# Hand-over of the transposed value-row banks: a separate scratch word for each copy that releases a bank

A Trainium2 kernel in raw Bass, reviewed for correctness before it was run.

## The reference

~~~python
import jax, jax.numpy as jnp
from jax import lax
import numpy as np
D_MODEL = 1024
BATCH = 1
SEQ = 256
DEPTH = 2
DEC_BATCH = 8
DEC_SEQ = 1
PAST_LEN = 2048
PAGE_SIZE = 128
POOL_WIDTH = D_MODEL // 2
POOL_WINDOWS = (2, 4, 8, 16)
POOL_GROUPS = len(POOL_WINDOWS)
POOL_GROUP_DIM = POOL_WIDTH // POOL_GROUPS
POOL_BUF = max(POOL_WINDOWS) - 1
RET_HEADS = 8
RET_HEAD_DIM = 64
RET_WIDTH = RET_HEADS * RET_HEAD_DIM
RET_CHUNK = 128
ROPE_THETA = 10000.0
MIX_WIDTH = POOL_WIDTH + RET_WIDTH
IN_WIDTH = POOL_WIDTH + 4 * RET_WIDTH
D_FF = 2816
N_EXPERTS = 8
TOP_K = 2
D_FF_EXPERT = 1408
N_DENSE = (DEPTH + 1) // 2
N_MOE = DEPTH // 2
PLE_DIM = 256
NORM_EPS = 1e-6
kernel_name = "hymba_pool_retention_moe_step"
def rmsnorm(x, g):
    xf = x.astype(jnp.float32)
    y = xf * lax.rsqrt(jnp.mean(xf * xf, axis=-1, keepdims=True) + NORM_EPS)
    return (y * g.astype(jnp.float32)).astype(x.dtype)
def rope(x, pos):
    half = RET_HEAD_DIM // 2
    inv = ROPE_THETA ** (-jnp.arange(half, dtype=jnp.float32) / half)
    ang = pos.astype(jnp.float32)[:, None] * inv[None, :]
    cos = jnp.cos(ang)[None, :, None, :]
    sin = jnp.sin(ang)[None, :, None, :]
    xf = x.astype(jnp.float32)
    x1, x2 = xf[..., :half], xf[..., half:]
    return jnp.concatenate([x1 * cos - x2 * sin, x1 * sin + x2 * cos], axis=-1)
def pool_mixer(u, buf, pos0, w_pool, scale):
    B, L, _ = u.shape
    xp = jnp.concatenate([buf.astype(u.dtype), u], axis=1)
    c = jnp.cumsum(xp.astype(jnp.float32), axis=1)
    c = jnp.pad(c, ((0, 0), (1, 0), (0, 0)))
    end = c[:, POOL_BUF + 1:POOL_BUF + 1 + L]
    pos = pos0 + jnp.arange(L)
    means = []
    for g, w in enumerate(POOL_WINDOWS):
        sl = slice(g * POOL_GROUP_DIM, (g + 1) * POOL_GROUP_DIM)
        s = end[:, :, sl] - c[:, POOL_BUF + 1 - w:POOL_BUF + 1 - w + L, sl]
        cnt = jnp.minimum(pos + 1, w).astype(jnp.float32)[None, :, None]
        means.append(s / cnt)
    mean = jnp.concatenate(means, axis=-1)
    d = (mean - u.astype(jnp.float32)).reshape(B, L, POOL_GROUPS, POOL_GROUP_DIM)
    y = jnp.einsum('blgc,gcd->blgd', d, w_pool.astype(jnp.float32)).reshape(B, L, POOL_WIDTH)
    y = y * scale.astype(jnp.float32)
    return y, xp[:, -POOL_BUF:]
def retention(q, k, v, S0):
    B, L, H, D = q.shape
    C = RET_CHUNK if L % RET_CHUNK == 0 else L
    n = L // C
    log_g = jnp.log1p(-jnp.power(2.0, -5.0 - jnp.arange(H, dtype=jnp.float32)))
    idx = jnp.arange(C, dtype=jnp.float32)
    rel = idx[:, None] - idx[None, :]
    dmask = jnp.where(rel >= 0, jnp.exp(log_g[:, None, None] * jnp.maximum(rel, 0.0)), 0.0)
    xi = jnp.exp(log_g[None, :] * (idx[:, None] + 1.0))
    zeta = jnp.exp(log_g[None, :] * (C - 1.0 - idx)[:, None])
    g_c = jnp.exp(log_g * C)
    def to_chunks(t):
        return t.reshape(B, n, C, H, D).swapaxes(0, 1)
    def step(S, qkv):
        qc, kc, vc = qkv
        sc = jnp.einsum('bnhd,bmhd->bhnm', qc, kc) * dmask[None]
        inner = jnp.einsum('bhnm,bmhe->bnhe', sc, vc)
        cross = jnp.einsum('bnhd,bhde->bnhe', qc, S) * xi[None, :, :, None]
        S = S * g_c[None, :, None, None] + jnp.einsum('bmhd,bmhe->bhde', kc * zeta[None, :, :, None], vc)
        return S, inner + cross
    S, o = lax.scan(step, S0.astype(jnp.float32), (to_chunks(q), to_chunks(k), to_chunks(v)))
    return o.swapaxes(0, 1).reshape(B, L, H, D), S
def mixer(hn, buf, S, pos0, w_in, w_pool, pool_scale, w_o):
    B, L, _ = hn.shape
    z = jnp.einsum('bld,de->ble', hn, w_in)
    u = z[..., :POOL_WIDTH]
    q, k, v, g = jnp.split(z[..., POOL_WIDTH:], 4, axis=-1)
    pos = pos0 + jnp.arange(L)
    q = rope(q.reshape(B, L, RET_HEADS, RET_HEAD_DIM), pos)
    k = rope(k.reshape(B, L, RET_HEADS, RET_HEAD_DIM), pos) * (RET_HEAD_DIM ** -0.5)
    v = v.reshape(B, L, RET_HEADS, RET_HEAD_DIM).astype(jnp.float32)
    o, S_new = retention(q, k, v, S)
    mu = jnp.mean(o, axis=-1, keepdims=True)
    var = jnp.mean(jnp.square(o - mu), axis=-1, keepdims=True)
    o = ((o - mu) * lax.rsqrt(var + NORM_EPS)).reshape(B, L, RET_WIDTH)
    o = o * jax.nn.silu(g.astype(jnp.float32))
    pool_out, buf_new = pool_mixer(u, buf, pos0, w_pool, pool_scale)
    mix = jnp.concatenate([pool_out, o], axis=-1).astype(hn.dtype)
    return jnp.einsum('ble,ed->bld', mix, w_o), buf_new, S_new.astype(S.dtype)
def swiglu(x, wg, wu, wd):
    h = jax.nn.silu(jnp.einsum('bld,df->blf', x, wg)) * jnp.einsum('bld,df->blf', x, wu)
    return jnp.einsum('blf,fd->bld', h, wd)
def moe(x, w_router, wg, wu, wd):
    logits = jnp.einsum('bld,de->ble', x.astype(jnp.float32), w_router.astype(jnp.float32))
    vals, idx = lax.top_k(logits, TOP_K)
    wts = jax.nn.softmax(vals, axis=-1)
    gates = jnp.sum(jax.nn.one_hot(idx, N_EXPERTS, dtype=jnp.float32) * wts[..., None], axis=-2)
    y = jnp.zeros(x.shape, jnp.float32)
    for e in range(N_EXPERTS):
        y = y + gates[..., e:e + 1] * swiglu(x, wg[e], wu[e], wd[e]).astype(jnp.float32)
    return y.astype(x.dtype)
def layer(i, h, p_l, buf, S, pos0, norm1, w_in, w_pool, pool_scale, w_o, norm2,
          ffn_w_gate, ffn_w_up, ffn_w_down, moe_router, moe_w_gate, moe_w_up, moe_w_down,
          w_ple, w_ple_gate):
    mix, buf_new, S_new = mixer(rmsnorm(h, norm1[i]), buf, S, pos0, w_in[i], w_pool[i], pool_scale[i], w_o[i])
    h = h + mix
    hn = rmsnorm(h, norm2[i])
    j = i // 2
    if i % 2 == 0:
        f = swiglu(hn, ffn_w_gate[j], ffn_w_up[j], ffn_w_down[j])
    else:
        f = moe(hn, moe_router[j], moe_w_gate[j], moe_w_up[j], moe_w_down[j])
    h = h + f
    gate = jax.nn.sigmoid(jnp.einsum('bld,de->ble', h, w_ple_gate[i]).astype(jnp.float32))
    e = jnp.einsum('blp,pd->bld', p_l, w_ple[i]).astype(jnp.float32)
    h = h + (gate * e).astype(h.dtype)
    return h, buf_new, S_new
def setup_inputs(seed: int = 0) -> dict:
    key = jax.random.key(seed)
    ks = jax.random.split(key, 24)
    f32 = jnp.float32
    nrm = lambda k, s, sc: jax.random.normal(k, s, f32) * sc
    return {
        "x_prompt": nrm(ks[0], (BATCH, SEQ, D_MODEL), 1.0),
        "x_sample": nrm(ks[1], (DEC_BATCH, DEC_SEQ, D_MODEL), 1.0),
        "state_pool": nrm(ks[2], (DEPTH, DEC_BATCH, POOL_BUF, POOL_WIDTH), 1.0),
        "state_ret": nrm(ks[3], (DEPTH, DEC_BATCH, RET_HEADS, RET_HEAD_DIM, RET_HEAD_DIM), 0.5),
        "p_prompt": nrm(ks[4], (DEPTH, BATCH, SEQ, PLE_DIM), 1.0),
        "p_sample": nrm(ks[5], (DEPTH, DEC_BATCH, DEC_SEQ, PLE_DIM), 1.0),
        "norm1": 1.0 + nrm(ks[6], (DEPTH, D_MODEL), 0.05),
        "w_in": nrm(ks[7], (DEPTH, D_MODEL, IN_WIDTH), D_MODEL ** -0.5),
        "w_pool": nrm(ks[8], (DEPTH, POOL_GROUPS, POOL_GROUP_DIM, POOL_GROUP_DIM), POOL_GROUP_DIM ** -0.5),
        "pool_scale": 1.0 + nrm(ks[9], (DEPTH, POOL_WIDTH), 0.1),
        "w_o": nrm(ks[10], (DEPTH, MIX_WIDTH, D_MODEL), MIX_WIDTH ** -0.5),
        "norm2": 1.0 + nrm(ks[11], (DEPTH, D_MODEL), 0.05),
        "ffn_w_gate": nrm(ks[12], (N_DENSE, D_MODEL, D_FF), D_MODEL ** -0.5),
        "ffn_w_up": nrm(ks[13], (N_DENSE, D_MODEL, D_FF), D_MODEL ** -0.5),
        "ffn_w_down": nrm(ks[14], (N_DENSE, D_FF, D_MODEL), D_FF ** -0.5),
        "moe_router": nrm(ks[15], (N_MOE, D_MODEL, N_EXPERTS), D_MODEL ** -0.5),
        "moe_w_gate": nrm(ks[16], (N_MOE, N_EXPERTS, D_MODEL, D_FF_EXPERT), D_MODEL ** -0.5),
        "moe_w_up": nrm(ks[17], (N_MOE, N_EXPERTS, D_MODEL, D_FF_EXPERT), D_MODEL ** -0.5),
        "moe_w_down": nrm(ks[18], (N_MOE, N_EXPERTS, D_FF_EXPERT, D_MODEL), D_FF_EXPERT ** -0.5),
        "w_ple": nrm(ks[19], (DEPTH, PLE_DIM, D_MODEL), PLE_DIM ** -0.5),
        "w_ple_gate": nrm(ks[20], (DEPTH, D_MODEL, D_MODEL), D_MODEL ** -0.5),
        "final_norm": 1.0 + nrm(ks[21], (D_MODEL,), 0.05),
    }
def reference(x_prompt, x_sample, state_pool, state_ret, p_prompt, p_sample, norm1, w_in, w_pool,
              pool_scale, w_o, norm2, ffn_w_gate, ffn_w_up, ffn_w_down, moe_router, moe_w_gate,
              moe_w_up, moe_w_down, w_ple, w_ple_gate, final_norm):
    hp, hs = x_prompt, x_sample
    Bp = x_prompt.shape[0]
    pool_p, ret_p, pool_s, ret_s = [], [], [], []
    for i in range(DEPTH):
        buf0 = jnp.zeros((Bp, POOL_BUF, POOL_WIDTH), x_prompt.dtype)
        S0 = jnp.zeros((Bp, RET_HEADS, RET_HEAD_DIM, RET_HEAD_DIM), x_prompt.dtype)
        hp, bp, sp = layer(i, hp, p_prompt[i], buf0, S0, 0, norm1, w_in, w_pool, pool_scale, w_o, norm2,
                           ffn_w_gate, ffn_w_up, ffn_w_down, moe_router, moe_w_gate, moe_w_up, moe_w_down,
                           w_ple, w_ple_gate)
        hs, bs, ss = layer(i, hs, p_sample[i], state_pool[i], state_ret[i], PAST_LEN, norm1, w_in, w_pool,
                           pool_scale, w_o, norm2, ffn_w_gate, ffn_w_up, ffn_w_down, moe_router, moe_w_gate,
                           moe_w_up, moe_w_down, w_ple, w_ple_gate)
        pool_p.append(bp); ret_p.append(sp); pool_s.append(bs); ret_s.append(ss)
    y_prompt = rmsnorm(hp, final_norm)
    y_sample = rmsnorm(hs, final_norm)
    return (y_prompt, y_sample, jnp.stack(pool_p), jnp.stack(ret_p), jnp.stack(pool_s), jnp.stack(ret_s))
_drawn_inputs = setup_inputs
def setup_inputs(seed=0):
    import zlib
    import numpy as np
    out = dict(_drawn_inputs(seed))
    spreads = {}
    factors = {}
    for name, (base, spread) in spreads.items():
        noise = np.random.default_rng([zlib.crc32(name.encode()), seed]).standard_normal(out[name].shape)
        drawn = base * np.exp(spread * noise) if base else spread * noise
        out[name] = __import__('jax').numpy.asarray(drawn.astype(out[name].dtype))
    for name, factor in factors.items():
        out[name] = (out[name] * factor).astype(out[name].dtype)
    return out
~~~

## The kernel before

This version failed with a data race:

~~~text
RaceCondition: Single-core race (core 0)
WRITE(given_85) without proper synchronization with prior op WRITE(given_85) which is DVE instruction #41, but this WRITE is only synchronized with DVE instructions through #34.
Prior Instruction I-9132 : DVE TensorCopy wait:S[rows_copied]>=1 out=[dt.float32@given_85_set:[[1, 1], [1, 1]]] in=[dt.float32@bank5_set:[[512, 1], [1, 1]]]  update:S[side_free]++1
Current Instruction I-9135 : DVE TensorCopy wait:S[rows_copied]>=2 out=[dt.float32@given_85_set:[[1, 1], [1, 1]]] in=[dt.float32@bank6_set:[[512, 1], [1, 1]]]  update:S[side_free]++1
~~~

Parts that the change does not touch are left out, as marked.

~~~python
from contextlib import ExitStack
import numpy as np
import concourse.bass as bass
from concourse import mybir
F32 = mybir.dt.float32
F32R = mybir.dt.float32r
I32 = mybir.dt.int32
ALU = mybir.AluOpType
ACT = mybir.ActivationFunctionType
AX_X = mybir.AxisListType.X
P = 128
D = 1024
DC = D // P
NP = 256
NS = 8
T = NP + NS
DEPTH = 2
POOL_W = 512
PC = POOL_W // P
WINDOWS = (2, 4, 8, 16)
BUF = 15
HEADS, HD = 8, 64
RC = 512 // P
FF = 2816
NE = 8
FE = 1408
PLE = 256
EPS = 1e-6
PAST = 2048
CAP = 96
CH = 128
STEPS = ((0, 512), (512, 512), (1024, 384))
PAD = 16
LANE = 32
UNIT = 2048
AHEAD = 2
LOW_COLS, HIGH_COLS = 17408, 7168
LANDINGS = 16
LOOK = 5632
CONST = {}
# ... lines 41 to 47 left out
NCONST = _at
FIRST_CONST = P + 1
# ... lines 50 to 102 left out
Z_ORDER = ((512, "q"), (1024, "k"), (1536, "v"), (0, "u"), (2048, "g"))
W_IN = [("w_in", 0, DC, at + 256 * j, 256) for at, _ in Z_ORDER for j in range(2)]
W_O = [("w_o", 0, DC, 256 * j, 256) for j in range(4)]
PLEU = [("w_ple", 0, 2, 0, D)] + [("w_ple_gate", 0, DC, 256 * j, 256) for j in range(4)]
EC = FE // P
GROUPS = (EC + 1) // 2
# ... lines 109 to 120 left out
PART, PART_CHUNKS, PART_FULL = part_units()
PART_UNITS = len(PART)
STEP_UNITS, STEP_CHUNKS, STEP_FULL = 2 * PART_UNITS, 2 * PART_CHUNKS, 2 * PART_FULL
assert FF == 2 * FE
GU_UNITS = 2 * DC
DOWN = EC
PHASES = [("gu", 0)]
# ... lines 128 to 130 left out
MOE_AT, MOE_COLS = {}, []
# ... lines 132 to 134 left out
FF_UNITS = (STEP_UNITS, len(MOE_COLS))
PLE_FULL = DC - 1 + 4
U_MIX, A_MIX, F_MIX = [0], [0], [0]
U_WO, U_FF, U_PLE, A_WO, A_FF, A_PLE, F_FF = [], [], [], [], [], [], []
for _l in range(DEPTH):
    U_WO.append(U_MIX[_l] + len(W_IN))
    U_FF.append(U_WO[_l] + len(W_O) + _l)
# ... lines 142 to 149 left out
N_UNITS = U_MIX[DEPTH]
U_EMB = (U_PLE[0], U_FF[1] - 1)
PART_COLS = [(DC if kind != "down" else EC) * w * P for kind, _, w, _, _ in PART]
COLS, LOADS = [], []
def add_load(*cols):
    LOADS.append((len(COLS), len(cols)))
    COLS.extend(cols)
for _l in range(DEPTH):
    for _spec in W_IN + W_O + PLEU[:_l]:
        add_load(_spec[2] * _spec[4])
# ... lines 160 to 173 left out
def ring(sizes, room, fresh=-1):
    at, taken, out = 0, [], []
    for k, n in enumerate(sizes):
        if at + n > room or k == fresh:
            at = 0
        last = max((i for i, (a, b) in enumerate(taken) if a < at + n and at < b), default=-1)
        out.append((at, last))
        taken.append((at, at + n))
        at += n
    return out
LOW_RING = ring([sum(COLS[u:u + n]) for u, n in LOADS], LOW_COLS)
HIGH_AT, HIGH_LAST = zip(*ring(COLS, HIGH_COLS, U_FF[0] + PART_UNITS + 2 * GROUPS))
LOW_AT, LANDING, LOAD_AFTER = [], [], []
# ... lines 187 to 202 left out
SPLIT_AT = split_table()
def chunk_table():
    table, count = {}, 0
    def unit(u, chunks):
# ... lines 207 to 210 left out
        table[chunks[-1]] = (True, u + 1)
    for l in range(DEPTH):
        for j in range(len(W_IN)):
            unit(U_MIX[l] + j, [A_MIX[l] + 2 * j, A_MIX[l] + 2 * j + 1])
# ... lines 215 to 222 left out
CHUNK_FULL = chunk_table()
PARTS_AT = {0: 0, 1: 8, 2: 16, 3: 24, 5: 32}
SQUARES_AT = {1: 0, 3: 8, 4: 16, 6: 24}
GAIN = {0: 0, 1: 2, 3: 1}
NORM_STAGE = {(0, "norm2"): 1, (1, "norm1"): 3, (2, "norm1"): 6}
NORM_ORDER = {(0, "norm1"): 0} | {k: i + 1 for i, k in enumerate(NORM_STAGE)}
AFTER = [["norm1"], [], [], [], [], [],
# ... lines 230 to 234 left out
AMID = {8: 1, 9: 3}
ROPE_AFTER = {4: 0, 5: 1}
LAST = (["norm2"], ["tr0", "tr2", "tr4", "lg", "lt", "tr5", "rt", "pos", "tr1", "tr3", "over"])
TOKEN_ORDER = (0, 2, 4, 5, 1, 3)
LANES = {"o0": 2, "o1": 2, "S": 2, "va": RC}
SIDE, FULL = {}, {}
_at = _full = 0
for _l in range(DEPTH):
    for _group in AFTER + [LAST[_l]]:
        for _s in _group:
            SIDE[_l, _s] = _at
            _at += 1
            _full += LANES.get(_s, 1)
            FULL[_l, _s] = _full
    for _s, _last in [("sc00", "sc01"), ("sc10", "sc11")] + [(f"rb{_c}", f"rb{RC - 1}") for _c in range(RC)]:
        FULL[_l, _s] = FULL[_l, _last]
SIDE[DEPTH, "norm1"] = _at
FULL[DEPTH, "norm1"] = _full + 1
SIDE_MOE = _at
HID_ORDER = ((0, 1, 2),) + ((2, 0, 1),) * (NE - 1)
PAIRS, STEPS_IN = NE // 2, DC // 2
VALS = NE + 2
BY_DMA = NE - 2
SPARE = T + CAP
GATHER_AFTER = {1: 0, 5: 1, 7: 2, 9: 3}
HID_AFTER = {3: (2, 0), 7: (1,)}
FIRST_GATHER_AFTER = {1: 2, 3: 3}
FIRST_RG_AFTER = 9
RG_AFTER = {1: 6, 3: 4, 5: 4}
FIRST_HID_AFTER = {2: 0, 3: 1, 4: 2}
SUM_AFTER = {11: (0, 1), 12: (2, 3), 13: (4, 5), 14: (6, 7)}
LAST_SCATTER_AFTER = {3: (0, 1), 5: (2, 3), 7: (4, 5), 9: (6, 7)}
def hid_turn(e, b):
    return 3 * e + HID_ORDER[e].index(b)
def hid_slot(e, f):
    return f if f < 8 else 8 + 3 * (e % 2) + f - 8
OVER_PE, OVER_DVE = 1 + EC + DC, 2 + EC + DC
def program(nc, t):
    with ExitStack() as ctx:
        at = [16512]
        def place(name, shape, dt=F32, offset=None):
            n = 4 * int(np.prod(shape[1:]))
            if offset is None:
                offset = at[0]
                at[0] += (n + 31) // 32 * 32
            return nc.alloc_sbuf_tensor_at(name, list(shape), dt, offset=offset)
        def sem(name):
            return ctx.enter_context(nc.semaphore(name))
        const = place("const", [P, NCONST])
        low_at = at[0]
        raw = place("raw", [P, LOW_COLS])
        wlo = place("wlo", [P, LOW_COLS], F32R, low_at)
        whi = place("whi", [P, HIGH_COLS], F32R)
        h = place("h", [P, DC, T])
        x_at, ple_at = at[0], at[0] + 8 * DC * T
        xh = place("xh", [P, DC, T], F32R)
        xl = place("xl", [P, DC, T], F32R)
        ph = place("ph", [P, 2, T], F32R)
        pl = place("pl", [P, 2, T], F32R)
        gains = place("gains", [P, 5, DC])
        pscale = place("pscale", [P, DEPTH, PC])
        ssum = place("ssum", [P, T])
        sq = place("sq", [P, 2, T])
        rstd = place("rstd", [P, T])
        hrow = place("hrow", [P, P])
        wr = place("wr", [P, DC, NE])
        arena = at[0]
        qk = place("qk", [P, 2, RC, T])
        first = place("first", [P, DC, T], F32, arena)
        wsum_at = at[0]
        wsum = place("wsum", [P, PC, PAD + T])
        v = place("v", [P, RC, T], F32, wsum_at)
        sg = place("sg", [P, RC, T])
        upad = place("upad", [P, PC, PAD + T])
        sbd = place("sbd", [P, RC, P])
        o = place("o", [P, RC, T])
        S = place("S", [P, NS, RC, HD])
        kv_at = at[0]
        vb = [place("vb0", [P, NS // 2, RC, HD], F32, ple_at), place("vb1", [P, NS // 2, RC, HD])]
        buf = place("buf", [NS * BUF, POOL_W])
        utail = place("utail", [BUF + NS, POOL_W], F32, at[0] - 4 * POOL_W)
        s2 = place("s2", [P, RC, HD])
        vs2 = place("vs2", [64, RC, HD])
        qm = place("qm", [P, NS, RC, 2])
        vsm, qkp, qkv = (place(n, [P, RC, NS]) for n in ("vsm", "qkp", "qkv"))
        warm = place("warm", [1, 1])
        given = place("given", [1, 1])
        wpool = place("wpool", [P, PC, P])
        pin = place("pin", [P, 2, T])
        mix_at = at[0]
        mh = place("mh", [P, DC, T], F32R)
        ml = place("ml", [P, DC, T], F32R)
        assert at[0] <= 229344, at[0]
        kz = place("kz", [P, 2, 512], F32, mix_at)
        vrow = place("vrow", [P, 2, RC, 2, HD], F32, mix_at + 4096)
        sc = place("sc", [P, 2, RC, CH], F32, mix_at + 4096 + 4096)
        qxi = place("qxi", [P, RC, CH], F32, mix_at + 4096 + 4096 + 4096)
        oc = place("oc", [P, RC, T], F32, mix_at + 4 * RC * T)
        osq = place("osq", [P, RC, T], F32, mix_at + 12 * RC * T)
        og = place("og", [P, RC, T], F32, arena)
        rvar = place("rvar", [P, T], F32, x_at)
        fh = place("fh", [P, EC, T], F32R, arena)
        fl = place("fl", [P, EC, T], F32R, arena + 4 * EC * T)
        tg = place("tg", [P, 2, T], F32, mix_at)
        hv = place("hv", [P, 2, T], F32, mix_at + 8 * T)
        esb = (place("esb0", [P, DC, T], F32, arena), place("esb1", [P, DC, T], F32, x_at + 4 * DC * T))
        sgp = place("sgp", [P, 2, T], F32, arena + 4 * DC * T)
        cur = [arena]
        def moe(name, shape, dt=F32):
            x = place(name, shape, dt, cur[0])
            cur[0] += (4 * int(np.prod(shape[1:])) + 31) // 32 * 32
            return x
        xth = moe("xth", [P, 3, D], F32R)
        xtl = moe("xtl", [P, 3, D], F32R)
        xg = [place(f"xg{a}", [P, D], F32, arena + 4 * a * D) for a in range(2)]
        xt = place("xt", [P, 3, D], F32, arena + 4 * 3 * D)
        r = {n: moe("r_" + n, [P, 3, NE]) for n in
             ("lg", "eq", "key", "one", "two", "lg2", "t2", "sel", "pos", "over")}
        selr = moe("selr", [P, 3, NE], F32R)
        upperr = moe("upperr", [P, P], F32R)
        onesr = moe("onesr", [P, 1], F32R)
        trow = moe("trow", [P, T])
        m1, m2, kx, dm, w1, w2 = (moe(n, [P, 3]) for n in ("m1", "m2", "kx", "dm", "w1", "w2"))
        rs = moe("rs", [P, 3])
        vals = moe("vals", [P, 3, VALS])
        rgv = moe("rgv", [P, 3, 2, VALS], F32R)
        rgs = moe("rgs", [P, 2, 2, VALS])
        lgs = moe("lgs", [NE, T])
        over1 = moe("over1", [P, 1])
        flag = moe("flag", [1, 1], I32)
        empty = moe("empty", [P, 2])
        spare = moe("spare", [P, 1])
        from_row, to_row = moe("from_row", [P, PAIRS, 2], I32), moe("to_row", [P, BY_DMA // 2, 2], I32)
        pickT = moe("pickT", [P, T], F32R)
        hid = moe("hid", [P, FE])
        xeh = moe("xeh", [P, DC, 2, CAP], F32R)
        assert cur[0] <= mix_at, (cur[0], mix_at)
        xel = moe("xel", [P, DC, 2, CAP], F32R)
        pick = moe("pick", [P, 3, 2, CAP], F32R)
        hh = moe("hh", [P, 14, CAP], F32R)
        hl = moe("hl", [P, 14, CAP], F32R)
        assert cur[0] <= mix_at + 8 * DC * T, (cur[0], mix_at)
        dead = 16512 + 4 * CONST["cos"][0]
        assert CONST["zeta"][0] - CONST["cos"][0] >= 2 * D
        yh = place("yh", [P, D], F32R, dead)
        yl = place("yl", [P, D], F32R, dead + 4 * D)
        ys = [place(f"ys{a}", [P, D], F32, dead + 4 * a * D) for a in range(2)]
        owt = place("owt", [P, 2, EC * P], F32, arena)
        ohid = place("ohid", [P, EC, T], F32, arena + 8 * EC * P)
        assert 8 * EC * P + 4 * EC * T <= 8 * 3 * D
        osg = place("osg", [P, T], F32, dead)
        orow = place("orow", [P, T], F32, dead + 4 * 512)
        ocol = place("ocol", [P, 3], F32, dead + 8 * 512)
        hg = place("hg", [P, DC, T], F32, x_at)
        BLK = ((0, P), (1, P), (2, NS))
        bank = [ctx.enter_context(nc.psum_tensor(f"bank{i}", [P, 512], F32)) for i in range(8)]
        raw_landed = [sem(f"raw_landed{i}") for i in range(LANDINGS)]
        hi_ready, lo_ready, unit_used = sem("hi_ready"), sem("lo_ready"), sem("unit_used")
        x_in, gains_in, top_in = [sem(f"x_in{i}") for i in range(4)], sem("gains_in"), sem("top_in")
        first_in, const_in, layer_in = sem("first_in"), sem("const_in"), sem("layer_in")
        first_hi, first_lo, first_sq, first_sums = sem("first_hi"), sem("first_lo"), sem("first_sq"), sem("first_sums")
        still = sem("still")
        pool_kept, state_out, y_out = sem("pool_kept"), sem("state_out"), sem("y_out")
        acc_full, acc_free = sem("acc_full"), sem("acc_free")
        side_full, side_free = sem("side_full"), sem("side_free")
        part_hi, part_lo, sq_ready, ss_added = sem("part_hi"), sem("part_lo"), sem("sq_ready"), sem("ss_added")
        std_ready = sem("std_ready")
        zeroed, cosed, roped, silu_g = sem("zeroed"), sem("cosed"), sem("roped"), sem("silu_g")
        s_decayed, s_ready, qm_ready = sem("s_decayed"), sem("s_ready"), sem("qm_ready")
        qkp_ready, vsm_ready = sem("qkp_ready"), sem("vsm_ready")
        qxi_ready, wsummed, d_ready = sem("qxi_ready"), sem("wsummed"), sem("d_ready")
        osq_ready, og_ready, stdv_ready = sem("osq_ready"), sem("og_ready"), sem("stdv_ready")
# ... lines 407 to 464 left out
        tokens = nc.dram_tensor("tokens", [T, D], F32, kind="Internal").ap()
        summed = nc.dram_tensor("summed", [SPARE, D], F32, kind="Internal").ap()
        v_rows = nc.dram_tensor("v_rows", [2, NS, RC * HD], F32, kind="Internal").ap()
# ... lines 468 to 557 left out
        def _(pe):
# ... lines 559 to 565 left out
            def chunk(at, n, u, k, w, m, xhi, xlo, row_ready=None):
# ... lines 567 to 569 left out
                H = unit_hi(u).rearrange("p (k w) -> p k w", k=k)
                L = unit_lo(u).rearrange("p (k w) -> p k w", k=k)
# ... lines 572 to 585 left out
            def first_pair(u):
                H = unit_hi(u).rearrange("p (k w) -> p k w", k=DC)
                L = unit_lo(u).rearrange("p (k w) -> p k w", k=DC)
# ... lines 589 to 601 left out
            def two_chunks(u, n, xhi, xlo, before):
                pe.wait_ge(lo_ready, u + 1)
                H = unit_hi(u).rearrange("p (k w) -> p k w", k=DC)
                L = unit_lo(u).rearrange("p (k w) -> p k w", k=DC)
# ... lines 606 to 613 left out
            def four_chunks(u, n, before, norm, norm_after):
                for first_row, rows in ((0, 6), (6, 2)):
                    for c in range(4):
# ... lines 617 to 619 left out
                        H = unit_hi(u + c // 2).rearrange("p (k w) -> p k w", k=DC)
                        L = unit_lo(u + c // 2).rearrange("p (k w) -> p k w", k=DC)
# ... lines 622 to 668 left out
            def side_step(l, name):
# ... lines 670 to 673 left out
                if name in ("norm1", "norm2"):
                    pe.wait_ge(first_in, 16)
                    if l + i == 0:
                        for c in range(4):
                            pe.wait_ge(first_sums, c + 1)
                            mm = pe.matmul(b[:, 0:T], mean, first[:, 2 * c, :], start=(c == 0), stop=(c == 3))
                    elif l == DEPTH:
                        pe.wait_ge(ss_added, SQUARES_AT[6] + DC - 2)
                        pe.matmul(b[:, 0:T], mean, ssum[:, :], start=True, stop=False)
# ... lines 683 to 688 left out
                elif name[:2] in ("kt", "vt"):
                    blk = int(name[2])
                    if name[0] == "k":
                        pe.wait_ge(roped, 2 * (l + 1))
# ... lines 693 to 702 left out
                elif name[:2] == "sc":
                    pe.wait_ge(side_free, i + 1 - 3)
                    blk = int(name[2]) * CH
                    pe.wait_ge(roped, 2 * (l + 1))
                    for c in range(RC):
# ... lines 708 to 729 left out
                elif name in ("o0", "o1"):
                    blk = int(name[1])
                    pe.wait_ge(side_free, max(SIDE[l, f"sc{blk}1"], SIDE[l, f"vt{blk}"]) + 1)
                    if blk:
# ... lines 734 to 747 left out
                elif name[:2] == "qS":
                    mm = state_products(l, int(name[2]), b)
                elif name == "qk":
                    pe.wait_ge(qkp_ready, l + 1)
# ... lines 752 to 756 left out
                elif name[:2] == "wp":
                    g = int(name[2])
                    pe.wait_ge(d_ready, PC * l + g + 1)
                    mm = pe.matmul(b[:, 0:T], wpool[:, g, :], wsum[:, g, PAD:PAD + T], start=True, stop=True)
                elif name[:2] == "mu":
                    pe.wait_ge(side_free, SIDE[l, "o1"] + 1)
                    mm = pe.matmul(b[:, 0:T], C("hmean"), o[:, int(name[2]), :], start=True, stop=True)
                elif name == "va":
                    pe.wait_ge(osq_ready, RC * (l + 1))
# ... lines 766 to 769 left out
                elif name[:2] == "rb":
                    pe.wait_ge(side_free, SIDE[l, "va"] + 1)
                    lane = slice(int(name[2]) * LANE, int(name[2]) * LANE + 2)
                    mm = pe.matmul(b[:, 0:T], hrow[lane, :], rvar[lane, :], start=True, stop=True)
                elif name == "lg":
# ... lines 775 to 783 left out
                elif name[:2] == "tr":
                    j, half = divmod(int(name[2]), 2)
                    w = BLK[j][1]
                    pe.wait_ge(hg_ready, 4 * (half + 1))
# ... lines 788 to 843 left out
            def scatter(e, m):
                b = bank[scatter_bank(e, m)]
                last = e == NE - 1
                e -= BY_DMA
                if m == 0:
                    pe.wait_ge(pickt_ready, e + 1)
                if m in ((0, 4) if last else (0, 1)):
                    pe.wait_ge(y_lo, 2 * e + (m > 0) + 1)
                if not last or m < 2:
                    pe.wait_ge(h_added, DC * (e + 1) + m - 1)
                elif m >= 6:
# ... lines 855 to 858 left out
            def gate_up(e, i):
# ... lines 860 to 867 left out
                H, L = unit_hi(u), unit_lo(u)
                X, Y = xeh[:, k, e % 2, :], xel[:, k, e % 2, :]
# ... lines 870 to 883 left out
            def down(e, i):
                u = U_FF[1] + MOE_AT["d", e] + i
                pe.wait_ge(lo_ready, u + 1)
                H, L = unit_hi(u), unit_lo(u)
# ... lines 888 to 898 left out
                X, Y = hh[:, hid_slot(e, i), :], hl[:, hid_slot(e, i), :]
# ... lines 900 to 987 left out
            for l in range(DEPTH):
# ... lines 989 to 999 left out
                for first_row in (0, PC):
                    for m in range(4):
                        u, n = U_WO[l] + m // 2, A_WO[l] + m
                        H = unit_hi(u).rearrange("p (k w) -> p k w", k=DC)
                        L = unit_lo(u).rearrange("p (k w) -> p k w", k=DC)
# ... lines 1005 to 1044 left out
                for j in range(4):
                    if l and j == 0:
                        two_chunks(U_PLE[1] + 1, A_PLE[1] + 8, mh, ml, PARTS_AT[5])
                    else:
                        unit_pair(U_PLE[l] + 1 + j, A_PLE[l] + 8 + 2 * j, mh, ml, (part_lo, PARTS_AT[2]) if j == 0 else None)
            side_step(DEPTH, "norm1")
        @block.scalar
        def _(act):
# ... lines 1053 to 1210 left out
            for m in range(5, DC):
                act.activation(first[:, m, :], h[:, m, :], ACT.Square).then_inc(first_sq, 1)
            for l in range(DEPTH):
                for j in range(10):
                    ahead(U_MIX[l] + j)
# ... lines 1216 to 1288 left out
                        for m in range(DC):
                            act.activation(mh[:, m, :], h[:, m, :], ACT.Copy).then_inc(o_mh, 1)
                else:
                    feed_forward()
                    for m in range(DC):
                        h_final(act, 2, m)
                        part(2, m)
                if l == 0:
                    ahead(U_PLE[l])
                for j in range(4):
                    gate(l, 2 * j)
                    ahead(U_PLE[l] + 1 + j)
                    if l and j >= 2:
                        finish_one(6, 2 * j)
                    gate(l, 2 * j + 1)
                    if j == 3:
                        act.activation(rstd[0:1, 0:1], rstd[0:1, 0:1], ACT.Sqrt)
                    if not (l and j >= 2):
                        finish_one(6 if l else 3, 2 * j)
                    finish_one(6 if l else 3, 2 * j + 1)
            norm(DEPTH, "norm1")
        @block.vector
        def _(dve):
            steps = 0
            def step(ins):
                nonlocal steps
                steps += 1
                ins.then_inc(dve_step, 1)
                dve.wait_ge(dve_step, steps)
            def lo(u):
                dve.wait_ge(hi_ready, u + 1)
                dve.tensor_tensor(unit_lo(u), unit_raw(u), unit_hi(u).bitcast(F32), ALU.subtract).then_inc(lo_ready, 1)
            def ahead(u):
                if u + AHEAD < N_UNITS:
                    lo(u + AHEAD)
            def finish(stage, m):
                n = PARTS_AT[stage] + m
                dve.wait_ge(part_hi, n + 1)
                if stage in GAIN:
                    dve.scalar_tensor_tensor(out=xl[:, m, :], in0=h[:, m, :], scalar=gains[:, GAIN[stage], m:m + 1],
                                             in1=xh[:, m, :].bitcast(F32), op0=ALU.mult,
                                             op1=ALU.subtract).then_inc(part_lo, 1)
                else:
                    dve.tensor_tensor(ml[:, m, :], h[:, m, :], mh[:, m, :].bitcast(F32), ALU.subtract).then_inc(part_lo, 1)
            def feed_forward():
                for half in range(2):
                    n = Count(half)
                    for i, (kind, c, w, a, full) in enumerate(PART):
                        lo(n.unit + i + AHEAD)
                        if i + half == 0:
                            side_step(0, "norm2")
                        for m in range(w):
                            if m < w - 1:
                                dve.wait_ge(acc_full, n.full + (full + 1))
                            else:
                                dve.wait_ge(unit_used, n.unit + (i + 1))
                            b = bank[(n.chunk + a + m) % 4][:, 0:T]
                            if kind == "gate":
                                dve.tensor_tensor(tg[:, m, :], b, rstd[:, :], ALU.mult).then_inc(acc_free, 1)
                            elif kind == "up":
                                dve.wait_ge(scaled_f, n.hidden + (c + m + 1))
                                dve.tensor_tensor(hv[:, m, :], b, tg[:, m, :], ALU.mult).then_inc(acc_free, 1)
                            else:
                                dve.tensor_tensor(h[:, c, :], h[:, c, :], b, ALU.add).then_inc(acc_free, 1)
                        if kind == "up":
                            for m in range(w):
                                dve.wait_ge(f_hi, n.hidden + (c + m + 1))
                                dve.tensor_tensor(fl[:, c + m, :], hv[:, m, :], fh[:, c + m, :].bitcast(F32),
                                                  ALU.subtract).then_inc(f_lo, 1)
            def side(l, name):
                dve.wait_ge(side_full, FULL[l, name])
                return bank[side_bank(l, name)]
            def side_step(l, name):
                if name in ("norm1", "norm2"):
                    dve.wait_ge(std_ready, NORM_ORDER[l, name] + 1)
                    dve.reciprocal(rstd[:, :], rstd[:, :]).then_inc(side_free, 1)
                    dve.wait_ge(side_free, SIDE[l, name] + 1)
                    return
                b = side(l, name)
                if name[:2] == "kt":
                    last = dve.tensor_tensor(kz[:, int(name[2]), :].rearrange("p (a d) -> p a d", a=HEADS),
                                             b[:, :].rearrange("p (a d) -> p a d", a=HEADS),
                                             C("zeta").unsqueeze(2).to_broadcast([P, HEADS, HD]), ALU.mult)
                elif name[:2] == "vt":
                    dve.wait_ge(rows_copied, 3 * l + 2 + int(name[2]))
                    last = dve.tensor_copy(given[:, :], b[0:1, 0:1])
                elif name == "vs":
                    dve.wait_ge(zeroed, 4 * (l + 1))
                    dve.tensor_copy(vsm[:, :, :], v[:, :, NP:T]).then_inc(vsm_ready, 1)
                    dve.wait_ge(rows_copied, 3 * l + 1)
                    last = dve.tensor_copy(given[:, :], b[0:1, 0:1])
                elif name[:2] == "sc":
                    hp = int(name[3])
                    last = dve.tensor_tensor(sc[:, hp, :, :], b[:, :].rearrange("p (c n) -> p c n", c=RC),
                                             decay[:, hp, :, :], ALU.mult)
                elif name == "win":
                    dve.wait_ge(acc_free, A_MIX[l] + 16)
                    last = dve.tensor_tensor(wsum[:, :, PAD + NP:], b[:, 0:PC * NS].rearrange("p (g s) -> p g s", g=PC),
                                             upad[:, :, PAD + NP:], ALU.add)
                elif name == "S":
                    dve.wait_ge(zeroed, 4 * (l + 1))
                    half = RC * HD
                    first_half = b[:, 0:half].rearrange("p (c e) -> p c e", c=RC)
                    for hp in range(2):
                        rows = slice(hp * HD, (hp + 1) * HD)
                        last = dve.tensor_copy(sbd[rows, :, rows], first_half[rows, :, :])
                    last.then_inc(sbd_ready, 1)
                    step(dve.tensor_tensor(s2[:, :, :], first_half, C("gchunk").unsqueeze(2).to_broadcast([P, RC, HD]), ALU.mult))
                    last = dve.tensor_tensor(s2[:, :, :], s2[:, :, :], b[:, half:2 * half].rearrange("p (c e) -> p c e", c=RC),
                                             ALU.add)
                elif name in ("o0", "o1"):
                    a = int(name[1]) * CH
                    last = dve.tensor_copy(o[:, :, a:a + CH], b[:, :].rearrange("p (c n) -> p c n", c=RC))
                elif name[:2] == "qS":
                    src = b[0:HD, 0:NS * RC].rearrange("p (s c a) -> p a c s", s=NS // 2, c=RC)
                    own = slice(NP + int(name[2]) * (NS // 2), NP + (int(name[2]) + 1) * (NS // 2))
                    dve.tensor_copy(o[0:HD, :, own], src[:, 0, :, :])
                    last = dve.tensor_copy(o[HD:P, :, own], src[:, 1, :, :])
                elif name == "qk":
                    dve.wait_ge(vsm_ready, l + 1)
                    step(dve.scalar_tensor_tensor(out=qkv[:, :, :], in0=b[:, 0:RC * NS].rearrange("p (c s) -> p c s", c=RC),
                                                  scalar=float(HD), in1=vsm[:, :, :], op0=ALU.mult, op1=ALU.mult))
                    dve.wait_ge(side_free, SIDE[l, "qS1"] + 1)
                    last = dve.tensor_tensor(o[:, :, NP:T], o[:, :, NP:T], qkv[:, :, :], ALU.add)
                elif name == "tail":
                    last = dve.tensor_copy(utail[:, :], b[0:BUF + NS, :])
                elif name[:2] == "wp":
                    g = int(name[2])
                    dve.wait_ge(mix_hi, 8 * l + g + 1)
                    last = dve.scalar_tensor_tensor(out=ml[:, g, :], in0=b[:, 0:T], scalar=pscale[:, l, g:g + 1],
                                                    in1=mh[:, g, :].bitcast(F32), op0=ALU.mult, op1=ALU.subtract)
                elif name[:2] == "mu":
                    c = int(name[2])
                    if c == 0:
                        dve.wait_ge(side_free, SIDE[l, "o1"] + 1)
                    last = dve.tensor_tensor(oc[:, c, :], o[:, c, :], b[:, 0:T], ALU.subtract)
                elif name == "va":
                    dve.wait_ge(stdv_ready, l + 1)
                    last = dve.reciprocal(rvar[:, :], rvar[:, :])
                elif name[:2] == "rb":
                    c = int(name[2])
                    dve.wait_ge(og_ready, RC * l + c + 1)
                    dve.tensor_tensor(og[:, c, :], og[:, c, :], b[:, 0:T], ALU.mult).then_inc(side_free, 1)
                    if c:
                        mix_part(l, c - 1)
                    return
                last.then_inc(side_free, 1)
            def rope(l, a):
                qs = (sg, o)[a]
                dve.wait_ge(swapped[a], 64 * (l + 1))
                step(dve.tensor_tensor(qs[:, :, :], qs[:, :, :], C("sin").unsqueeze(1).to_broadcast([P, RC, T]), ALU.mult))
                dve.wait_ge(cosed, 2 * l + a + 1)
                dve.tensor_tensor(qk[:, a, :, :], qk[:, a, :, :], qs[:, :, :], ALU.add).then_inc(roped, 1)
            def mix_part(l, c):
                dve.wait_ge(mix_hi, 8 * l + PC + c + 1)
                dve.tensor_tensor(ml[:, PC + c, :], og[:, c, :], mh[:, PC + c, :].bitcast(F32),
                                  ALU.subtract).then_inc(mix_lo, 1)
            def z_chunk(l, c):
                n = A_MIX[l] + c
                chunk_full(dve, n)
                part, i = divmod(c, 4)
                dst = (qk[:, 0, i, :], qk[:, 1, i, :], v[:, i, :], upad[:, i, PAD:PAD + T], sg[:, i, :])[part]
                if part == 1:
                    dve.scalar_tensor_tensor(out=dst, in0=bank[n % 4][:, 0:T], scalar=float(HD) ** -0.5, in1=rstd[:, :],
                                             op0=ALU.mult, op1=ALU.mult).then_inc(acc_free, 1)
                else:
                    dve.tensor_tensor(dst, bank[n % 4][:, 0:T], rstd[:, :], ALU.mult).then_inc(acc_free, 1)
            def pool_diff(l, g):
                dve.wait_ge(wsummed, PC * l + g + 1)
                dve.wait_ge(side_free, SIDE[l, "win"] + 1)
                early = C("early").rearrange("p (g n) -> p g n", g=PC)[:, g, :]
                step(dve.tensor_tensor(wsum[:, g, PAD:2 * PAD], wsum[:, g, PAD:2 * PAD], early, ALU.mult))
                dve.scalar_tensor_tensor(out=wsum[:, g, PAD:], in0=wsum[:, g, PAD:], scalar=1.0 / WINDOWS[g],
                                         in1=upad[:, g, PAD:], op0=ALU.mult, op1=ALU.subtract).then_inc(d_ready, 1)
            def add_h(n, m):
                chunk_full(dve, n)
# ... lines 1465 to 1490 left out
            def route():
# ... lines 1492 to 1494 left out
                for j, w in BLK:
                    last = dve.tensor_copy(r["lg"][0:w, j, :], b[0:w, j * NE:(j + 1) * NE])
                last.then_inc(side_free, 1)
                dve.wait_ge(side_free, SIDE[1, "lt"] + 1)
                best(r["lg"], m1, r["one"])
# ... lines 1500 to 1666 left out
            for half in range(2):
                lo_half(1, half)
            for l in range(DEPTH):
                for j in range(10):
                    if j != 7:
# ... lines 1672 to 1739 left out
                for j in range(4):
# ... lines 1741 to 1744 left out
                    if l == 0:
                        if j == 3:
                            ahead(U_PLE[0] + 1 + j)
                        for m in (2 * j, 2 * j + 1):
                            finish(3, m)
            side_step(DEPTH, "norm1")
            for m in range(DC):
                dve.scalar_tensor_tensor(out=h[:, m, :], in0=h[:, m, :], scalar=gains[:, 4, m:m + 1], in1=rstd[:, :],
                                         op0=ALU.mult, op1=ALU.mult).then_inc(y_ready, 1)
        @block.gpsimd
        def _(pool):
# ... lines 1756 to 1815 left out
            for m in range(0, DC, 2):
                if m >= 4:
                    pool.wait_ge(first_sq, m // 2 * 2 - 3)
                pool.tensor_tensor(first[:, m, :], first[:, m, :], first[:, m + 1, :], ALU.add).then_inc(first_sums, 1)
            for l in range(DEPTH):
                if l:
                    pool.wait_ge(gated, DC)
# ... lines 1823 to 1917 left out
_OUTS = {"y": [P, DC, T], "new_pool_prompt": [DEPTH, 1, BUF, POOL_W],
         "new_ret_prompt": [DEPTH, 1, HEADS, HD, HD], "new_pool_sample": [DEPTH, NS, BUF, POOL_W],
         "new_ret_sample": [DEPTH, P, NS, RC, HD]}
def kernel(**inputs):
    import concourse.bacc as bacc
# ... lines 1923 to 1933 left out
    arrays = {
        "x": columns(a["x_prompt"], a["x_sample"], D),
        "p": np.ascontiguousarray(np.stack([columns(a["p_prompt"][l], a["p_sample"][l], PLE) for l in range(DEPTH)], 1)),
        "gains": by_partition(np.concatenate([a["norm1"], a["norm2"], a["final_norm"][None]])),
        "pscale": by_partition(a["pool_scale"]),
# ... lines 1939 to 1956 left out
    arrays["state_ret"] = np.ascontiguousarray(
        a["state_ret"].reshape(DEPTH, NS, RC, 2, HD, HD).transpose(0, 3, 4, 1, 2, 5).reshape(DEPTH, P, NS, RC, HD))
    arrays["w_pool"] = np.ascontiguousarray(a["w_pool"].transpose(0, 2, 1, 3))
    nc = bacc.Bacc("TRN2", target_bir_lowering=False, num_devices=1)
    t = {k: nc.dram_tensor(f"in_{k}", list(x.shape), F32, kind="ExternalInput").ap() for k, x in arrays.items()}
    t |= {k: nc.dram_tensor(f"out_{k}", s, F32, kind="ExternalOutput").ap() for k, s in _OUTS.items()}
# ... lines 1963 to 1965 left out
    return (y[:NP].reshape(1, NP, D), y[NP:].reshape(NS, 1, D), got["out_new_pool_prompt"],
            got["out_new_ret_prompt"], got["out_new_pool_sample"],
            got["out_new_ret_sample"].reshape(DEPTH, 2, HD, NS, RC, HD).transpose(0, 3, 4, 1, 2, 5)
            .reshape(DEPTH, NS, HEADS, HD, HD))
~~~

## The change

The transposed value rows are copied out of their side banks elsewhere and counted by `rows_copied`. The vector engine still returns those banks in side order, with a one-element copy that increments `side_free`. The change widens `given` from one word to `3 * DEPTH` words and gives each release copy its own: `3 * l` for `vs`, and `3 * l + 1 + block` for the two `vt` blocks. No two release copies then write the same bytes, so no extra wait is needed between them.

~~~diff
--- before.py
+++ after.py
@@ -317,9 +317,9 @@
         vs2 = place("vs2", [64, RC, HD])
         qm = place("qm", [P, NS, RC, 2])
         vsm, qkp, qkv = (place(n, [P, RC, NS]) for n in ("vsm", "qkp", "qkv"))
         warm = place("warm", [1, 1])
-        given = place("given", [1, 1])
+        given = place("given", [1, 3 * DEPTH])
         wpool = place("wpool", [P, PC, P])
         pin = place("pin", [P, 2, T])
         mix_at = at[0]
         mh = place("mh", [P, DC, T], F32R)
@@ -1370,14 +1370,14 @@
                                              b[:, :].rearrange("p (a d) -> p a d", a=HEADS),
                                              C("zeta").unsqueeze(2).to_broadcast([P, HEADS, HD]), ALU.mult)
                 elif name[:2] == "vt":
                     dve.wait_ge(rows_copied, 3 * l + 2 + int(name[2]))
-                    last = dve.tensor_copy(given[:, :], b[0:1, 0:1])
+                    last = dve.tensor_copy(given[:, 3 * l + 1 + int(name[2]):3 * l + 2 + int(name[2])], b[0:1, 0:1])
                 elif name == "vs":
                     dve.wait_ge(zeroed, 4 * (l + 1))
                     dve.tensor_copy(vsm[:, :, :], v[:, :, NP:T]).then_inc(vsm_ready, 1)
                     dve.wait_ge(rows_copied, 3 * l + 1)
-                    last = dve.tensor_copy(given[:, :], b[0:1, 0:1])
+                    last = dve.tensor_copy(given[:, 3 * l:3 * l + 1], b[0:1, 0:1])
                 elif name[:2] == "sc":
                     hp = int(name[3])
                     last = dve.tensor_tensor(sc[:, hp, :, :], b[:, :].rearrange("p (c n) -> p c n", c=RC),
                                              decay[:, hp, :, :], ALU.mult)
~~~

## The check

The check is the build for the chip, then a run in the instruction-level simulator with its race detector on. The run must end, and the outputs must be finite and agree with the reference within bounds. The ways it can end:

A. it passes
B. a data race: two accesses to the same memory (SBUF, PSUM or DRAM) that nothing orders, a PSUM bank conflict among them
C. a semaphore race: a wait that different increments can meet, or an increment or clear that is not ordered with a wait and can change what the wait sees
D. deadlock or hang: instructions wait on each other for ever, whether the build finds the cycle, the simulator stops, or the run times out
E. NaN or inf turns up in an output or on the way
F. wrong values: finite, but they differ from the reference by more than the check allows
G. a read of memory that was never written or still holds another tile's data, or an access out of bounds
H. the build refuses the kernel: no space, an operand or instruction that the hardware rules do not allow, or a check of the builder such as low-precision accumulation
I. the chip stops the program with an error

## The review, before the run

**The reported race.** The two instructions waited on `rows_copied` >= 1 and >= 2, which are `vs` and `vt0` of layer 0. Both wrote the single word of `given`, and nothing made the second wait for the first. The Trainium skill (VectorE: DVE Perf Modes) says the pipeline drain between vector ops does not make a later access safe, so the report was sound.

**New indices.** Layer 0 writes columns 0 (`vs`), 1 (`vt0`) and 2 (`vt1`). Layer 1 writes 3, 4 and 5. Every column is written once, the largest end is 6 = `3 * DEPTH`, and each slice is [1, 1], matching `b[0:1, 0:1]`. In the code shown nothing reads `given`, so only write-after-write mattered.

**Placement.** `place` rounds up to 32 bytes. The old 4 bytes and the new 24 both take 32, so `wpool`, `pin`, `mix_at` and all later offsets stay put.

**Aliases of the wider row.** `given` starts at arena + 44960. In the MoE layout `xel` covers arena + 42080 to 48224, so all 24 bytes lie under `xel[:, 3, 1, 48:54]`. That buffer is filled only after routing. `route` waits on `side_free` for `SIDE[1, "lt"] + 1`, a count that includes the increments of all release copies. The dense layer's `fh` and `fl` end at arena + 23232 and do not reach it.

**Semaphore counts.** The waits on `rows_copied` are `3 * l + 1`, `3 * l + 2` and `3 * l + 3`, consistent with three increments per layer. Each branch still ends in one `last.then_inc(side_free, 1)`, so the `SIDE` numbering is unchanged.

**Side banks.** The release copy waits for `side_full` and then `rows_copied`, so the row copy has left the bank before the vector engine reads it. The tensor engine reuses a bank after `side_free`. No two engines are in that bank at once, which the PSUM collision rule requires.

**`vrow`.** It spans mix_at + 4096 to 8192, under `mh` and `oc`.
- Within a layer, `o0` and `o1` wait for `side_free` past `vt{blk}`, which follows `rows_copied`. `oc` is written after `side_free` passes `o1`.
- In layer 1 a new `vrow` lands on layer 0's `mh`. If the copier waits for that step's `side_full`, the in-order tensor engine has finished its gate matmuls on `mh`, and those waited on `part_lo`, so the vector reads of `mh` are covered too.

**`vsm`.** It reads `v`, which the same engine wrote in `z_chunk`. The `side_full` wait for `vs` comes after a transpose that needs those writes, so the read is ordered through the tensor engine.

**Numerics and uninitialised reads.** No result depends on `given`. Element [0, 0] of each side bank should be a transposed value.

**Least trust.** The code that performs the row copies and increments `rows_copied` is not shown. The previous run stopped at the second release copy of layer 0, so `vt1`, all of layer 1 and the reuse of the `vs` destination have not been exercised with this hand-over. Reuse of that destination needs the layer 0 transfer of the value rows to be complete. The state products and later tensor steps plausibly supply that order, but no visible line proves it. A leftover race there is the main risk, followed by a wait order in the copying engine that stalls in layer 1.

Chances: A 0.72, B 0.13, C 0.03, D 0.04, E 0.01, F 0.03, G 0.02, H 0.01, I 0.01.

Forecast: A

## The result

The version passed the check.

## Why

**The reported pair no longer meets.** The earlier run failed on two writes of the one word of `given`. The first waited on `rows_copied` >= 1, the second on >= 2. By `dve.wait_ge(rows_copied, 3 * l + 1)` and `3 * l + 2 + int(name[2])`, those are `vs` and `vt0` of layer 0. `rows_copied` speaks of the copying engine's progress and says nothing about the vector engine's own earlier write. The message puts it as "only synchronized with DVE instructions through #34", while the prior write was #41.

The change leaves the waits alone and takes away the shared bytes. The slices are `given[:, 3 * l:3 * l + 1]` and `given[:, 3 * l + 1 + int(name[2]):3 * l + 2 + int(name[2])]`. Over two layers they give words 0, 1, 2, 3, 4 and 5, each written once, and the tensor has `3 * DEPTH` = 6. Only this differs between the failing and the passing version, so the pair of runs decides the point.

**Nothing depends on the contents.** No printed line reads `given`. The copy matters for its increment: it runs after `side_full` and `rows_copied`, and it ends in `last.then_inc(side_free, 1)`. Each branch still adds exactly one, so every wait written with `SIDE` keeps its meaning.

**Nothing else moved.** `place` rounds to 32 bytes, so 4 bytes and 24 bytes take the same room. `wpool`, `pin` and `mix_at` keep their offsets, and with them every alias placed from `mix_at`. A row of more than 8 words would have shifted them.

**The wider row under the MoE layout.** `given` lies at arena + 44960, inside `xel`, which covers arena + 42080 to 48224. `route` waits with `dve.wait_ge(side_free, SIDE[1, "lt"] + 1)`. The printed `LAST` group holds no `vs` or `vt`, so those steps are numbered earlier and are counted in that wait. The code that fills `xel` is left out, so the order from `route` to that write is not shown.

**Slips that could have undone it (not run).**
- Without `int(name[2])`, `vt0` and `vt1` share a word. Whether other waits order the two writes is not settled by the printed lines.
- With start and end one lower, `vt0` falls on the word of `vs`, which is the pair already reported.
- With `3 * l` dropped, layer 1 writes layer 0's words again. The vector engine's own `dve.wait_ge(side_free, SIDE[l, name] + 1)` in layer 0's `norm2` step counts the layer 0 release copies, so those writes would still be ordered.
- With a width of 5, the slice of layer 1's `vt1` leaves the tensor.

**What stays open.** The copies that increment `rows_copied`, and the order between layer 0's use of `vrow` and layer 1's refill, are among the lines left out. The pass shows that the detector found no race there in the simulated run. It does not show which line provides the order. Whether all six words are needed, or three would have done, was not run.

## On a chip

No run on a chip is shown. The Trainium skill (PSUM — Partial Sum Buffer) says that two engines in one bank and quadrant at the same time raise an error and can spoil data, so the hand-over of the side banks rests on the waits on `side_full`, `rows_copied` and `side_free` holding under real timing. No printed line reads `given`, so its contents affect no result in the code shown; a write to it that landed after `xel` was filled could spoil `xel`.

## The review in hindsight

The forecast was right. The deciding step was to list the six columns, see each written once, and then check that 24 bytes round to the same 32 as before, so no later buffer moved. The byte offset under `xel` and the `SIDE[1, "lt"]` wait dealt with the one printed alias over the wider row, as far as the code shown goes.

One argument was too broad. The review said the page on vector perf modes shows that the drain "does not make a later access safe, so the report was sound". That page measures a read after a write on the same engine, whereas the report concerned two writes. The tool message alone, with its #41 against #34, was enough to accept the report.

The main remaining worry, a leftover race over the reuse of the `vs` destination, was covered by the 0.13 for a race. The run found none.

## What to carry to other kernels

When a tiny copy exists only to release a buffer through its increment, its destination is still a write that the race detector tracks. Give each such copy its own word, or order it after the previous one on its own engine; a wait on another engine's counter need not do that. After widening a scratch tensor in a hand-placed layout, check the rounded size, the largest index over all trips, and what else aliases the extra bytes and in what order it is written.
